# A change to a kernel

A Trainium2 kernel in raw Bass. Each change is traced through the code before it is run; then its result is given, and at the end why.

## The inputs

From the reference program:

~~~python
D_MODEL = 1024
BATCH = 1
SEQ = 256
DEPTH = 1
N_HEADS = 8
N_KV_HEADS = 2
HEAD_DIM = 64
WINDOW = 128
BLOCK = 128
ATTN_Q = N_HEADS * HEAD_DIM
ATTN_KV = N_KV_HEADS * HEAD_DIM
N_BUCKETS = 32
MAX_EXACT = N_BUCKETS // 2
MAX_DISTANCE = 128
GM_WIDTH = 512
GM_GROUPS = 4
GM_GROUP_DIM = GM_WIDTH // GM_GROUPS
GM_CHUNK = 128
IN_WIDTH = ATTN_Q + 2 * ATTN_KV + 2 * GM_WIDTH + 2 * D_MODEL
N_GROUPS = 4
EXPERTS_PER_GROUP = 8
N_EXPERTS = N_GROUPS * EXPERTS_PER_GROUP
TOP_K = 2
D_EXPERT = 512
MOE_BLOCK = 128
EPS = 1e-6
NEG = -1e30
DEPTH_2 = 2
CHUNK = 64
CONV_CH = 512
CONV_WIDTH = 3
GLA_HEADS = 4
GLA_DK = 64
GLA_DV = 128
GLA_KW = GLA_HEADS * GLA_DK
GLA_VW = GLA_HEADS * GLA_DV
GATE_RANK = 16
GATE_NORMALIZER = 16.0
GATE_LOG_MIN = -1.0
MIX_WIDTH = CONV_CH + GLA_VW
IN_WIDTH_2 = 3 * CONV_CH + 2 * GLA_KW + 2 * GLA_VW + GATE_RANK
D_FF = 2816
N_EXPERTS_2 = 8
D_FF_EXPERT = 2816
N_DENSE = (DEPTH_2 + 1) // 2
N_MOE = DEPTH_2 // 2
LN_EPS = 1e-5
RMS_EPS = 1e-6
def setup_inputs(seed=0):
    out = dict(first_inputs(seed))
    for name, value in second_inputs(seed + 1).items():
        if name != "x":
            out[name + "_2"] = value
    return out
def setup_inputs(seed=0):
    import zlib
    import numpy as np
    out = dict(_drawn_inputs(seed))
    spreads = {}
    factors = {'sinks': 4.456,
     'gm_ln_g': 3.038,
     'gm_ln_b': 2.764,
     'b_router_g': 8.0,
     'b_router_e': 3.885,
     'gk_b_2': 7.548,
     'gla_norm_w_2': 5.591}
    for name, (base, spread) in spreads.items():
        noise = np.random.default_rng([zlib.crc32(name.encode()), seed]).standard_normal(out[name].shape)
        drawn = base * np.exp(spread * noise) if base else spread * noise
        out[name] = jnp.asarray(drawn.astype(out[name].dtype))
    for name, factor in factors.items():
        out[name] = (out[name] * factor).astype(out[name].dtype)
    return out
~~~

## The kernel

This version passes the check below. Parts that the changes do not touch are left out, as marked.

~~~python
from contextlib import ExitStack
import math
import numpy as np
import concourse.bass as bass
from concourse import mybir
F32 = mybir.dt.float32
I32 = mybir.dt.int32
ALU = mybir.AluOpType
ACT = mybir.ActivationFunctionType
AX = mybir.AxisListType.X
P = 128
HALF = 64
D = 1024
KD = D // P
T = 256
TT = T // P
CH = 512
# ... lines 18 to 20 left out
HEADS, HD, GROUP_HEADS = 8, 64, 4
# ... lines 22 to 26 left out
LN_EPS = 1e-5
NG, EG = 4, 8
NE1 = NG * EG
F1 = 512
NE2 = 8
# ... lines 32 to 41 left out
ADA_CHUNKS = 6 * D // CH
SIDE1 = (0, 1, 2, 3, 0, 1, 2)
SIDE2 = (0, 1, 2, 3, 0, 1, 2, 3, 0)
# ... lines 45 to 47 left out
ALPHA = 4.0 ** 0.25
SH1, SC1, G1, SH2, SC2, G2 = range(6)
# ... lines 50 to 57 left out
class Count:
    def __init__(self, sem):
        self.sem, self.n = sem, 0
# ... lines 61 to 77 left out
def build(nc, a, out):
    with ExitStack() as ctx:
        def sb(name, shape, dt=F32):
            return ctx.enter_context(nc.sbuf_tensor(name, shape, dt))
        def sem(name):
            return ctx.enter_context(nc.semaphore(name))
# ... lines 84 to 86 left out
        tok = sb("tok", [P, TT, D])
        gB = sb("gB", [P, 2, D])
        rowB = sb("rowB", [P, 2, D])
# ... lines 90 to 105 left out
        w_router2 = sb("w_router2", [P, KD, NE2])
# ... lines 107 to 113 left out
        stat = sb("stat", [P, 128])
        newton = sb("newton", [P, 24])
        rt = sb("rt", [P, 320])
        vecC = rt[0:7 * KD, 0:P]
        rev = sb("rev", [P, NE1])
# ... lines 119 to 124 stand in the diff
        strict = sb("strict", [P, P])
        band_mask = sb("band_mask", [P, 2, P])
# ... lines 127 to 185 left out
        h_tok = view(3072, TT, D)
        xT = view(5120, KD, SL)
        y_slot = view(6144, D)
# ... lines 189 to 191 left out
        yT = view(7936, KD, CAP2)
        ada_w = view(3072, 2, KD, CH)
        ada_part = view(11264, 2, CH)
        ps = ctx.enter_context(nc.psum_tensor("ps", [P, 8, CH], F32))
        ring_full = [sem(f"ring_full{i}") for i in range(SLOTS)]
        ring_free = sem("ring_free")
        gate_piece = [sem(f"gate_piece{i}") for i in range(PIECES)]
        up_block = sem("up_block")
        down_piece = [sem(f"down_piece{i}") for i in range(PIECES)]
        tail_full = {n: sem(f"tail_{n}") for n in ("gate", "up", "down")}
        unit_free, tail_free = sem("unit_free"), sem("tail_free")
        v_full, v_free, a_full, a_free = sem("v_full"), sem("v_free"), sem("a_full"), sem("a_free")
        PH = [{n: sem(f"{n}_{ph}") for n in ("gate_full", "up_full", "silu_done", "hid_ready", "y_free", "y_full",
# ... lines 205 to 210 stand in the diff
        got_layer, got_gains = sem("got_layer"), sem("got_gains")
        stored = sem("stored")
        consts_step, first_consts, masks_ready, consts_ready = (
            sem(s) for s in ("consts_step", "first_consts", "masks_ready", "consts_ready"))
        got_rel, got_sinks = sem("got_rel"), sem("got_sinks")
        dist_ready, reached_ready = sem("dist_ready"), sem("reached_ready")
        act_step = sem("act_step")
        quads_ready = sem("quads_ready")
        names = ("cols_ready", "gate_cols", "tokens_normed", "hT_ready", "qkv_ready", "vn_ready", "scores_ready",
                 "probs_ready", "pT_ready", "ya_ready", "yb_ready", "merged_ready", "rows_used",
                 "router_logits", "glow_ready", "gk_abs", "gk_exp1", "gk_ready", "gla_in", "gla_scores",
                 "states_ready", "o_normed", "mix_ready", "sink_ready", "dve_step", "layer_used", "x_ready", "mod_read", "scale_ready", "chosen_ready", "fits_ready", "x_normed", "conv_ready")
        S = {s: Count(sem(s)) for s in names}
        H = {s: c.sem for s, c in S.items()}
        silu_c, exps_done, sink_exp, gk_e, gk_l, router_exp = (
            sem(s) for s in ("silu_c", "exps_done", "sink_exp", "gk_e", "gk_l", "router_exp"))
# ... lines 227 to 229 left out
        def slot(s, kt, cols):
            return ring[:, s, 0:kt * cols].rearrange("p (k n) -> p k n", k=kt)
        MOE1_SEQ = ADA_CHUNKS + 8 + 4 + 9
        FFN_SEQ = MOE1_SEQ + 3 * NE1 + 3 + 8
# ... lines 234 to 237 left out
        down_w = slot(moe2_slot(2), CH // P, D)
        tail_gate_w = ring[:, moe2_slot(3), 0:KD * TAIL].rearrange("p (k n) -> p k n", k=KD)
        tail_up_w = ring[:, moe2_slot(3), KD * TAIL:2 * KD * TAIL].rearrange("p (k n) -> p k n", k=KD)
# ... lines 241 to 246 stand in the diff
        A_HT = [A_FIRST - 4 - 3, A_FIRST + 24]
        A_MIX = [A_FIRST + 12 * layer for layer in range(2)]
        W_OUT_CUTS = [(0, 512), (512, 1024)]
        @block.sync
        def _(sp):
            r = Ring()
            def load(parts):
                s, _, free = r.take(len(parts))
                if free is not None:
                    sp.wait_ge(ring_free, free)
                at = 0
                for src in parts:
                    kt, n = src.shape[1], src.shape[2]
                    sp.dma_start(ring[:, s, at:at + kt * n].rearrange("p (k n) -> p k n", k=kt), src)\
# ... lines 261 to 267 left out
            def load_at(at, i, j, src):
                s, _, free = at(i, j)
                kt, n = src.shape[1], src.shape[2]
                sp.wait_ge(ring_free, free)
                sp.dma_start(slot(s, kt, n), src).then_inc(ring_full[s], 16)
# ... lines 273 to 278 left out
            def small(dst, src, got):
                sp.dma_start(dst, src, allow_slow_non_contiguous=True).then_inc(got, 16)
# ... lines 281 to 308 left out
            for layer in range(2):
# ... lines 310 to 313 left out
                if layer == 0:
# ... lines 315 to 317 left out
                    def load_chunk(c):
                        if c < 2:
                            sp.wait_ge(H["mix_ready"], 2)
                        else:
                            sp.wait_ge(ada_step, KD * (c - 1))
# ... lines 323 to 337 left out
            def load_unit(e, c0, waits):
                gate, up, down = expert_cols(wg, e, c0, CH), expert_cols(wu, e, c0, CH), expert_rows(wd, e, c0, CH)
                for p in range(PIECES):
                    sp.wait_ge(*waits(p))
                    sp.dma_start(gate_w[:, KP * p:KP * (p + 1), :], gate[:, KP * p:KP * (p + 1), :])\
                      .then_inc(gate_piece[p], 16)
                sp.wait_ge(*waits(PIECES))
                for p in range(PIECES):
                    sp.dma_start(up_w[:, KP * p:KP * (p + 1), :], up[:, KP * p:KP * (p + 1), :])\
                      .then_inc(up_block, 16)
                for f in range(PIECES):
                    sp.wait_ge(*waits(PIECES + 1 + f))
                    sp.dma_start(down_w[:, f:f + 1, :], down[:, f:f + 1, :]).then_inc(down_piece[f], 16)
            def load_tail(e, waits):
                c0 = UNITS * CH
                sp.wait_ge(*waits[0])
                sp.dma_start(tail_gate_w, expert_cols(wg, e, c0, TAIL)).then_inc(tail_full["gate"], 16)
                sp.wait_ge(*waits[1])
                sp.dma_start(tail_up_w, expert_cols(wu, e, c0, TAIL)).then_inc(tail_full["up"], 16)
                sp.wait_ge(*waits[2])
                sp.dma_start(tail_down_w, expert_rows(wd, e, c0, TAIL)).then_inc(tail_full["down"], 16)
# ... lines 359 to 364 left out
            more_units(0)
            with sp.Fori(1, NE2) as e:
# ... lines 367 to 375 stand in the diff
            def const(ins, wait=True):
                n[0] += 1
                ins.then_inc(consts_step, 1)
                if wait:
                    pool.wait_ge(consts_step, n[0])
            const(pool.memset(ident[:, :], 0.0))
            const(pool.affine_select(out=ident[:, :], in_=ident[:, :], compare_op=ALU.not_equal, fill=1.0, base=0,
                                     pattern=[[-1, P]], channel_multiplier=1), wait=False)
            const(pool.memset(ones[:, :], 1.0), wait=False)
# ... lines 385 to 393 left out
            const(pool.memset(starts[:, 0:1], -3e38), wait=False)
            for b, s in enumerate(bucket_starts()[MAX_EXACT - 1:]):
                const(pool.memset(starts[:, b + MAX_EXACT:b + MAX_EXACT + 1], s), wait=False)
# ... lines 397 to 404 left out
            for part, (sign, base) in enumerate(((-1, 0), (1, -1))):
                const(pool.affine_select(out=band_mask[:, part, :], in_=band_mask[:, part, :],
                                         compare_op=ALU.is_ge, fill=NEG, base=base,
                                         pattern=[[sign, P]], channel_multiplier=-sign), wait=False)
            pool.wait_ge(consts_step, n[0])
            pool.memset(stat[:, 118:119], 1.0).then_inc(masks_ready, 1)
            pool.dma_start(rowB[:, 0, 0:512], a["gm_ln_g"][0].partition_broadcast(P)).then_inc(got_rows, 16)
            pool.dma_start(rowB[:, 0, 512:1024], a["gm_ln_b"][0].partition_broadcast(P)).then_inc(got_rows, 16)
# ... lines 413 to 421 left out
            const(pool.iota(rev[:, :], [[-1, NE1]], base=NE1, channel_multiplier=0, allow_small_or_imprecise_dtypes=True),
                  wait=False)
            pool.wait_ge(consts_step, n[0])
            pool.memset(stat[:, 127:128], 1.0).then_inc(consts_ready, 1)
            pool.wait_ge(H["rows_used"], 1)
            pool.dma_start(rowB[:, 0, :], a["final_g"].partition_broadcast(P)).then_inc(got_rows, 16)
            def clear(layer):
                pool.wait_ge(H["hT_ready"], 2 + 4 * layer)
                pool.wait_ge(a_free, A_HT[layer])
                pool.memset(tok[:, :, :], 0.0).then_inc(cleared, 1)
                pool.memset(y_slot, 0.0).then_inc(cleared, 1)
                pool.memset(pickT, 0.0).then_inc(cleared, 1)
                if layer:
                    pool.memset(yT, 0.0).then_inc(cleared, 1)
            def load_rows(n, one, two):
                pool.wait_ge(H["rows_used"], n)
                for i, v in enumerate((one, two)):
                    pool.dma_start(rowB[:, i, :], v.partition_broadcast(P)).then_inc(got_rows, 16)
# ... lines 440 to 446 left out
        def _(act):
            def load(dst, src, s):
                act.dma_start(dst, src, allow_slow_non_contiguous=True).then_inc(s, 16)
# ... lines 450 to 480 left out
            def sec(s, m=0):
                return modT[:, m, s * KD:(s + 1) * KD]
            def ada_copies(m, c0, c1):
                for c in range(c0, c1):
                    bank = group()
                    act.activation(ada_rows[m, c], ps[:, bank, :], ACT.Copy).then_inc(a_free, 1)
# ... lines 487 to 552 left out
            def second_experts():
# ... lines 554 to 556 left out
                with act.If(flag == 1):
                    with act.Fori(0, NE2) as i:
# ... lines 559 to 565 left out
                with act.Else():
                    with act.Fori(0, NE2) as i:
                        dense_silu(q, i, S2)
            def tokens(spans):
                for t in range(TT):
                    for half in range(2):
                        bank = group()
                        dst, src = h_tok[:, t, half * CH:(half + 1) * CH], ps[:, bank, :]
                        if spans:
                            q = CH // KD
                            dst = h_tok[:, t, :].rearrange("p (k q) -> p q k", k=KD)[:, half * q:(half + 1) * q, :]
                            src = src.rearrange("p (q k) -> p q k", k=KD)
                        act.activation(dst, src, ACT.Copy).then_inc(a_free, 1)
            act.wait_ge(H["scale_ready"], 2)
            transposed(sec(SH2))
            tokens(True)
            act.wait_ge(H["router_logits"], 1)
            act.activation(rt[:, 96:104], rt[:, 80:88], ACT.Exp).then_inc(router_exp, 1)
            act.wait_ge(H["router_logits"], 2)
# ... lines 585 to 594 stand in the diff
                act.activation(gku, gku, ACT.Ln).then_inc(gk_l, 1)
                bank = group()
# ... lines 597 to 621 left out
        def _(dve):
            nv, nf = [0], [0]
            def step(ins, name="dve_step", wait=True):
                c = S[name]
                c.n += 1
                ins.then_inc(c.sem, 1)
                if wait:
                    dve.wait_ge(c.sem, c.n)
                return ins
# ... lines 631 to 635 left out
            def freed(ins):
                ins.then_inc(v_free, 1)
            def freed_wait(ins):
                ins.then_inc(v_free, 1)
                dve.wait_ge(v_free, nv[0])
# ... lines 641 to 670 left out
            step(dve.tensor_tensor(prev, prev, strict[:, :], ALU.mult), wait=False)
            step(dve.scalar_tensor_tensor(out=cur, in0=strict[:, :], scalar=1.0, in1=cur, op0=ALU.subtract, op1=ALU.mult))
            dve.tensor_tensor(prev, prev, cur, ALU.subtract).then_inc(dist_ready, 1)
# ... lines 674 to 678 left out
            def gates(m, one):
                for g in range(2):
                    for half in range(2):
                        b = group()
                        freed_wait(dve.tensor_scalar(gB[:, g, half * CH:(half + 1) * CH], ps[:, b, :], one, None, ALU.add))
            def bucket_table():
                b = group()
                dve.tensor_tensor(table[:, :, :], ps[:, b, 0:HEADS].unsqueeze(1).to_broadcast([P, QUAD, HEADS]),
                                  quad_mask[:, :].unsqueeze(2).to_broadcast([P, QUAD, HEADS]), ALU.mult)\
                   .then_inc(v_free, 1)
# ... lines 689 to 707 left out
            rows_got = 0
            def rstd(dst, src, mul, eps):
                n = src.shape[1]
                v, bits, t = (newton[:, 8 * i:8 * i + n] for i in range(3))
                step(dve.tensor_scalar(v, src, mul, eps, ALU.mult, ALU.add))
                step(dve.tensor_scalar(bits.bitcast(I32), v.bitcast(I32), 1, None, ALU.arith_shift_right))
                step(dve.tensor_scalar(dst.bitcast(I32), bits.bitcast(I32), -1.0, float(0x5f3759df),
                                       ALU.mult, ALU.add))
                for _ in range(3):
                    step(dve.tensor_tensor(t, dst, dst, ALU.mult))
                    step(dve.scalar_tensor_tensor(out=t, in0=t, scalar=-0.5, in1=v, op0=ALU.mult, op1=ALU.mult))
                    step(dve.scalar_tensor_tensor(out=dst, in0=t, scalar=1.5, in1=dst, op0=ALU.add, op1=ALU.mult))
# ... lines 720 to 727 left out
            def transposed(scale, shift):
# ... lines 729 to 734 left out
                dve.wait_ge(v_free, nv[0])
                step(dve.memset(stat[:, 122:123], 0.0), "hT_ready", wait=False)
            def sec(s, m=0):
                return modT[:, m, s * KD:(s + 1) * KD]
# ... lines 739 to 746 left out
            def ada_columns(m, c0, c1):
                b = group()
                freed(dve.tensor_tensor(modT[:, m, 4 * c0:4 * c1], ps[:, b, 0:4 * (c1 - c0)],
                                        (colA, colB)[m][:, 4 * c0:4 * c1], ALU.add))
# ... lines 751 to 783 left out
            def stats(v, t, i):
                at = 84 + 12 * t + 6 * i
                return dve.bn_stats(stat[:, at:at + 6], v[:, t, i * 512:(i + 1) * 512])
            def layer_norm(w, v, eps, done="dve_step"):
                m = w // 512
                for t in range(TT):
                    ins = dve.bn_aggr(stat[:, 108 + 2 * t:110 + 2 * t], stat[:, 84 + 12 * t:84 + 12 * t + 6 * m]
                                      .rearrange("p (a b) -> p a b", b=6))
                step(ins)
                step(dve.tensor_copy(stat[:, 80:82], stat[:, 108:112].rearrange("p (a b) -> p a b", b=2)[:, :, 1]))
                rstd(stat[:, 82:84], stat[:, 80:82], 1.0, eps)
                for t in range(TT):
                    step(dve.tensor_scalar(v[:, t, :], v[:, t, :], stat[:, 108 + 2 * t:109 + 2 * t],
                                           stat[:, 82 + t:83 + t], ALU.subtract, ALU.mult), done, wait=t == TT - 1)
# ... lines 798 to 847 left out
            for g in range(6):
# ... lines 849 to 851 left out
                step(dve.tensor_tensor(pg, pg, stat[:, 32 + st:32 + st + nh].unsqueeze(2)
                                       .to_broadcast([P, nh, CH // nh]), ALU.mult), "probs_ready", wait=False)
            for g in range(6):
                b = group()
                freed_wait(dve.tensor_copy(pT[:, g, :], ps[:, b, :]))
                step(dve.memset(stat[:, 126:127], 0.0), "pT_ready", wait=False)
# ... lines 858 to 860 left out
            dve.wait_ge(v_free, nv[0])
            step(dve.memset(stat[:, 120:121], 0.0), "ya_ready", wait=False)
# ... lines 863 to 870 left out
            def gated_sum(g, keep, cuts):
                for c0, c1 in cuts:
                    for t in range(TT):
                        b = group()
                        freed_wait(dve.tensor_tensor(tok[:, t, c0:c1], ps[:, b, 0:c1 - c0], gB[:, g, c0:c1], ALU.mult))
                        step(dve.scalar_tensor_tensor(out=x[:, t, c0:c1], in0=x[:, t, c0:c1], scalar=keep,
                                                      in1=tok[:, t, c0:c1], op0=ALU.mult, op1=ALU.add))
            def normed_sum(t, half, bank, gate):
                cols = slice(half * CH, (half + 1) * CH)
# ... lines 880 to 882 left out
                step(stats(x, t, half), wait=t == half == 1)
            gated_sum(0, 1.0, [(0, 512), (512, 1024)])
            step(rms(tok), "tokens_normed", wait=False)
# ... lines 886 to 920 left out
            step(dve.tensor_tensor(rt[:, 310:312], m2, m1, ALU.subtract), "router_logits", wait=False)
            step(dve.tensor_tensor(chosen_by[:, :, 0:NE1], first, second, ALU.add), "chosen_ready", wait=False)
# ... lines 923 to 931 left out
            def slots(layer, ne, cap, extra):
                if layer:
                    step(dve.memset(ps[:, 4:6, 0:4 * CAP2], 0.0), wait=False)
                b = group()
                step(dve.memset(slot_of[:, :, ne:ne + extra], -1.0), wait=False)
# ... lines 937 to 966 left out
            def dense_sum(q, downs, e, weight):
                dve.wait_ge(*downs)
                for t in range(TT):
                    for half in range(2):
                        dst = tok[:, t, half * CH:(half + 1) * CH]
                        ins = dve.scalar_tensor_tensor(out=dst, in0=ps[:, 2 * t + half, :], scalar=weight(t),
                                                       in1=dst, op0=ALU.mult, op1=ALU.add)
                ins.then_inc(q["y_free"], 1)
                dve.wait_ge(q["y_free"], e + 1)
            def weight_of(e):
                return lambda t: combine[:, t, bass.ds(e, 1)]
            def side(q, banks, i, k):
                dve.wait_ge(q["side_full"], i * len(banks) + (len(banks) + k + 1))
                return banks[k]
            def side_free(q, banks, ins, i, k):
                ins.then_inc(q["side_free"], 1)
                dve.wait_ge(q["side_free"], i * len(banks) + (len(banks) + k + 1))
# ... lines 984 to 993 left out
            def dispatched(q, banks, i, k, width):
                for c in range(2):
# ... lines 996 to 1007 stand in the diff
                                                    .rearrange("p (a b) -> p a b", a=TT)), i, k)
            def slot_product(q, i, per, j, n):
# ... lines 1010 to 1013 left out
            def first_slots(q, cap):
                width = EPG1 * cap
                build_picks(q, 0, EPG1, cap)
                dve.memset(stat[:, 126:127], 0.0).then_inc(q["side_free"], 5)
                dispatched(q, SIDE1, -1, 5, width)
                dve.memset(stat[:, 127:128], 0.0).then_inc(q["y_free"], 1)
                with dve.Fori(0, NE1 // 2) as i:
                    slot_product(q, i, 2, 0, F1 // P * cap)
                    combined(q, SIDE1, i, 0)
                    picked(q, SIDE1, i, 4, width)
                    build_picks(q, i + 1, EPG1, cap)
                    slot_product(q, i, 2, 1, F1 // P * cap)
# ... lines 1026 to 1034 stand in the diff
                    dve.wait_ge(q["side_full"], j + 1)
                    dve.tensor_copy(hT[:, 2 * j:2 * j + 2, :], ps[:, j, :].rearrange("p (k n) -> p k n", k=2))\
                       .then_inc(q["side_free"], 1)
                with dve.Fori(0, NE1 // 2) as i:
                    for j in range(per):
# ... lines 1040 to 1045 stand in the diff
                    return [slot_of[:, t, bass.ds(g, 1)] for t in range(TT)]
                def build_pick(g):
                    for t, place in enumerate(place_of(g)):
# ... lines 1049 to 1060 left out
                def slotted(i):
                    for half in range(2):
                        b = side(q, SIDE2, i, half)
                        side_free(q, SIDE2, dve.tensor_copy(y_slot[0:cap, half * CH:(half + 1) * CH], ps[0:cap, b, :]),
                                  i, half)
                build_pick(0)
                build_pickw(0)
# ... lines 1068 to 1073 stand in the diff
                        for h in range(2):
                            product(i * (UNITS + 1) + u + 1, i * halves + u * 2 + (h + 1), h * 2 * cap, 2 * cap,
                                    UP_BANKS[h])
                    slotted(i)
                    product(i * (UNITS + 1) + (UNITS + 1), i * halves + halves, 0, TAIL // P * cap, UP_BANKS[0])
                    combined(q, SIDE2, i, 2)
                    picked(q, SIDE2, i, 6, cap)
                    build_pickw(i + 1)
# ... lines 1082 to 1099 stand in the diff
                    first_slots(PH[0], CAP1)
                with dve.Else():
                    first_all(PH[0])
            def second_experts():
                flag = dve.value_load(fits[0:1, 1:2], min_val=0, max_val=1)
                with dve.If(flag == 1):
                    second_slots(PH[2], CAP2)
# ... lines 1107 to 1126 stand in the diff
                b = group()
                freed_wait(dve.tensor_copy(glT, ps[0:16, b, 0:T]))
                step(dve.memset(stat[:, 124:125], 0.0), "glow_ready", wait=False)
                rows_got += 16 if layer == 0 else 32
                dve.wait_ge(got_rows, rows_got)
                dve.wait_ge(a_free, A_MIX[layer] + 2)
                affine(x, rowB[:, 0, :], None if layer == 0 else rowB[:, 1, :])
                step(dve.memset(stat[:, 121:122], 0.0), "rows_used")
                for dst in (q2T, k2T, k_tok):
                    b = group()
                    freed_wait(dve.tensor_copy(dst, bank2(b)))
                b = group()
                dve.wait_ge(got_layer, 64 * (layer + 1))
                freed_wait(dve.tensor_tensor(gk, bank2(b), gkbB[:, :].unsqueeze(1).to_broadcast([P, 2, T]), ALU.add))
# ... lines 1141 to 1145 left out
                step(dve.scalar_tensor_tensor(out=gk, in0=gk, scalar=0.0, in1=gku, op0=ALU.min, op1=ALU.subtract))
# ... lines 1147 to 1154 left out
                step(dve.scalar_tensor_tensor(out=q2T, in0=q2T, scalar=DK ** -0.5, in1=ebT, op0=ALU.mult, op1=ALU.mult),
                     wait=False)
                step(dve.tensor_tensor(k2T, k2T, enbT, ALU.mult), wait=False)
# ... lines 1158 to 1162 left out
                step(dve.memset(stat[:, 125:126], 0.0), "gla_scores", wait=False)
# ... lines 1164 to 1173 left out
                step(dve.memset(stat[:, 126:127], 0.0), "states_ready", wait=False)
# ... lines 1175 to 1207 left out
                for t in range(TT):
                    step(dve.tensor_tensor(o8[:, GH * t:GH * t + GH, :], o8[:, GH * t:GH * t + GH, :],
                                           stat[:, 8 + GH * t:8 + GH * t + GH].unsqueeze(2).to_broadcast([P, GH, DV]),
                                           ALU.mult), "o_normed", wait=False)
                step(dve.memset(stat[:, 121:122], 0.0), "layer_used")
                for t in range(TT):
                    b = group()
                    freed_wait(dve.tensor_copy(ygT[:, :, t * P:(t + 1) * P], bank4(b)))
                    step(dve.memset(stat[:, 120:121], 0.0), "ya_ready", wait=False)
# ... lines 1217 to 1222 left out
                def gain_x():
                    nonlocal rows_got
                    rows_got += 32
                    dve.wait_ge(got_rows, rows_got)
                    affine(x, rowB[:, 0, :], rowB[:, 1, :])
                    step(dve.memset(stat[:, 121:122], 0.0), "rows_used")
                layer_norm(D, x, LN_EPS, "x_normed")
# ... lines 1230 to 1234 left out
                if layer == 0:
                    step(dve.memset(stat[:, 124:125], 0.0), "mix_ready")
                    gain_x()
# ... lines 1238 to 1247 left out
                    layer_norm(D, x, LN_EPS, "x_normed")
                    dve.wait_ge(ada_cols, ADA_CHUNKS)
# ... lines 1250 to 1256 stand in the diff
                    step(dve.tensor_tensor(rt[:, 16:18], m2, m1, ALU.subtract), wait=False)
                    step(dve.memset(rt[:, 18:32], 0.0), "router_logits", wait=False)
                    step(dve.tensor_tensor(chosen_by[:, :, 0:NE2], r2(160, 8), r2(176, 8), ALU.add), "chosen_ready",
                         wait=False)
# ... lines 1261 to 1265 left out
                    step(dve.tensor_tensor(r2(160, 8), r2(160, 8), w1.unsqueeze(2).to_broadcast([P, 2, 8]), ALU.mult))
                    step(dve.tensor_tensor(r2(176, 8), r2(176, 8), w2.unsqueeze(2).to_broadcast([P, 2, 8]), ALU.mult))
                    step(dve.tensor_tensor(combine[:, :, 0:8], r2(160, 8), r2(176, 8), ALU.add))
# ... lines 1269 to 1283 stand in the diff
            nv, na = [0], [0]
            owed = [0]
# ... lines 1286 to 1300 left out
            def free(n=1, to=ring_free):
                assert not owed[0]
                owed[0], owed_to[0] = n, to
            def gv_():
                if nv[0] >= 4:
                    pe.wait_ge(v_free, nv[0] - 3)
                nv[0] += 1
                return (nv[0] - 1) % 4
# ... lines 1309 to 1323 left out
            pe.transpose(ps[:, gv_(), 0:104], vecA, ident[0:104, 0:104]).then_inc(v_full, 1)
            pe.transpose(ps[:, gv_(), 0:96], vecB, ident[0:96, 0:96]).then_inc(v_full, 1)
            pe.wait_ge(got_spatial, 16)
            for t in range(2):
                transposes(lambda j: prob[:, 0, (2 * t + j) * P:(2 * t + j + 1) * P], 2, P, gv_()).then_inc(v_full, 1)
            row_group = {}
            def ada_product(m, c):
                s = take()
                bank = ga_()
                for half in range(2):
                    for g in range(4):
                        k = 4 * half + g
                        last = mm(ps[32 * g:32 * g + 32, bank, :], csT[:, m, k:k + 1].to_broadcast([P, 32]),
                                  slot(s, KD, CH)[:, k, :], start=(half == 0), stop=(half == 1))
                last.then_inc(a_full, 1)
                free()
                row_group[m, c] = na[0]
            def ada_turn(m, c, bank, at):
                pe.wait_ge(a_free, row_group[m, c])
                for f in range(4):
                    for h in range(2):
                        lo = f * P + h * HALF
                        last = mm(ps[h * HALF:(h + 1) * HALF, bank, at + f:at + f + 1], ada_rows[m, c][:, lo:lo + HALF],
                                  quad_sum[:, :], start=True, stop=True)
                return last
# ... lines 1349 to 1405 left out
            pe.wait_ge(v_free, nv[0])
# ... lines 1407 to 1411 left out
            ada_turn(0, 1, bank, 4).then_inc(v_full, 1)
# ... lines 1413 to 1417 left out
            ada_turn(0, 3, bank, 4).then_inc(v_full, 1)
# ... lines 1419 to 1504 left out
            for blk in range(2):
                pe.wait_ge(H["pT_ready"], 2 + 4 * blk)
                bank = gv_()
                for hd in range(HEADS):
                    base, kv = HD * (hd % 2), hd // GROUP_HEADS
                    dst = ps[base:base + HD, bank, (hd // 2) * P:(hd // 2 + 1) * P]
# ... lines 1511 to 1572 left out
            def ada_columns(c):
                pe.wait_ge(ada_step, KD * (c + 1))
                for f in range(4):
                    for h in range(2):
                        lo = f * P + h * HALF
                        last = mm(ps[h * HALF:(h + 1) * HALF, 6, 4 * c + f:4 * c + f + 1],
                                  ada_part[:, c % 2, lo:lo + HALF], ones[:, 0:1], start=True, stop=True)
                last.then_inc(ada_cols, 1)
# ... lines 1581 to 1674 left out
            def first_slots(q, at, cap):
                width, kf = EPG1 * cap, F1 // P
                first_dispatch(q, SIDE1, 5, width)
                with pe.Fori(0, NE1 // 2) as i:
# ... lines 1679 to 1681 left out
                    pe.wait_ge(q["y_free"], i + 1)
# ... lines 1683 to 1698 left out
                pe.wait_ge(q["y_free"], NE1 // 2 + 1)
                combine_(q, SIDE1, NE1 // 2, 0, width)
                pe.wait_ge(q["side_free"], 7 * (NE1 // 2 + 1) + 4)
            def second_slots(q, cap):
# ... lines 1703 to 1726 left out
                def unit(i, u):
# ... lines 1728 to 1739 left out
                    pe.wait_ge(q["y_free"], i * 2 + 1)
# ... lines 1741 to 1745 left out
                def turned(i):
                    pe.wait_ge(q["y_free"], i * 2 + 1)
# ... lines 1748 to 1774 left out
                pe.wait_ge(q["side_free"], 9 * NE2 + 11)
                combine_(q, SIDE2, NE2, 2, cap)
                pe.wait_ge(q["side_free"], 9 * (NE2 + 1) + 6)
            def settled():
                assert not owed[0]
                pe.wait_ge(v_free, nv[0])
# ... lines 1781 to 1790 left out
            def second_experts():
                assert r.seq == MOE2_SEQ
# ... lines 1793 to 1798 left out
            def find_slots(layer, ne):
# ... lines 1800 to 1806 left out
                bank = gv_()
# ... lines 1808 to 1810 left out
                    last = mm(ps[:, bank, at:at + ne], m1[:, :], chosen_by[:, 1, 0:ne], start=False, stop=True)
                last.then_inc(v_full, 1)
# ... lines 1813 to 1828 stand in the diff
                def features():
                    s = take()
                    for g in range(2):
                        feature_major(slot(s, KD, CH), h_rhs, (2 * g, 2 * g + 1), gv_()).then_inc(v_full, 1)
# ... lines 1833 to 1835 left out
                for g in range(2):
                    feature_major(w, h_rhs, (2 * g, 2 * g + 1), gv_()).then_inc(v_full, 1)
                bank = gv_()
# ... lines 1839 to 1842 left out
                bank = gv_()
# ... lines 1844 to 1860 left out
                for t in range(TT):
                    token_major(h_lhs, slot(s, KD, CH), t, 0, CH, gv_()).then_inc(v_full, 1)
# ... lines 1863 to 1909 left out
                banks = [[ga_() for _ in cuts] for t in range(TT)]
# ... lines 1911 to 1915 left out
                for t in range(TT):
                    pe.wait_ge(H["o_normed"], 2 * layer + t + 1)
                    transposes(lambda j: o_tok[:, t, j * P:(j + 1) * P], 4, P, gv_()).then_inc(v_full, 1)
# ... lines 1919 to 1928 left out
                if layer == 0:
                    pe.wait_ge(H["mix_ready"], 2)
                    pe.wait_ge(v_free, nv[0])
# ... lines 1932 to 1960 left out
                    pe.wait_ge(PH[1]["y_free"], 1)
# ... lines 1962 to 1986 left out
~~~

## The check

Each version is built for the chip and then run in the instruction-level simulator with its race detector on. The run must end, and the outputs must be finite and agree with the reference within bounds. A version can fail by a data race, a semaphore race, a deadlock, NaN or inf, wrong values, a read of memory that it has not written, or a refusal by the build. The simulator fills memory that was never written with NaN and refuses most reads of bytes that still belong to an earlier tile.

## Change 1, to the kernel above

~~~diff
--- before.py
+++ after.py
@@ -119,6 +119,7 @@
         combine = sb("combine", [P, TT, NE1 + EPG1])
         slot_of = sb("slot_of", [P, TT, NE1 + EPG1])
         chosen_by = sb("chosen_by", [P, TT, NE1])
+        gate_col = sb("gate_col", [P, KD])
         fits = sb("fits", [P, 2], I32)
         iota = sb("iota", [P, SL])
         ones = sb("ones", [P, P])
@@ -205,6 +206,7 @@
                                              "side_full", "side_free", "pick_ready")}
               for ph in ("moe1", "ffn", "moe2")]
         ada_step, ada_cols, cleared = (sem(s) for s in ("ada_step", "ada_cols", "cleared"))
+        x_summed, x_gained, tile_ready = sem("x_summed"), sem("x_gained"), sem("tile_ready")
         ada_full = [sem(f"ada_full{i}") for i in range(2)]
         got_x, got_vec, got_pos, got_spatial, got_router, got_rows = (
             sem(s) for s in ("got_x", "got_vec", "got_pos", "got_spatial", "got_router", "got_rows"))
@@ -241,6 +243,7 @@
         tail_down_w = slot(moe2_slot(4), TAIL // P, D)
         C_IN2 = [(1536, 2048), (0, 512), (2048, 2560), (512, 1024), (1024, 1536), (2560, 3072)]
         SPREAD_GROUP = [2 + i + 2 * (i >= 8) for i in range(16)]
+        ROWS_LN2 = 32 + 16 + 4 * 32 - 32
         A_GV = 4 + 2 + 4 + 16
         A_GB = A_GV + 2 * ADA_CHUNKS - 8
         A_FIRST = 2 + 12 + 2 + 4 + 2 * ADA_CHUNKS + 16
@@ -367,9 +370,10 @@
                 load_unit(e, 0, lambda j: (unit_free, e * (FREES * UNITS) + (j + 1 - FREES)))
                 load_tail(e, [(tail_free, e * 2 - 1), (tail_free, e * 2), (PH[2]["y_full"], e)])
                 more_units(e)
-            sp.wait_ge(H["x_ready"], 1)
-            sp.dma_start(out[0].rearrange("(t p) d -> p t d", p=P), x[:, :, :]).then_inc(stored, 16)
-            sp.wait_ge(stored, 16)
+            for t in range(TT):
+                sp.wait_ge(tile_ready, t + 1)
+                sp.dma_start(out[0][t * P:(t + 1) * P, :], x[:, t, :]).then_inc(stored, 16)
+            sp.wait_ge(stored, 16 * TT)
         @block.gpsimd
         def _(pool):
             n = [0]
@@ -585,10 +589,11 @@
             act.activation(rt[:, 312:314], rt[:, 310:312], ACT.Exp).then_inc(router_exp, 1)
             act.wait_ge(H["mix_ready"], 1)
             first_experts()
-            ada_copies(1, 9, ADA_CHUNKS)
             for layer in range(2):
                 act.wait_ge(H["scale_ready"], 3 + 2 * layer)
                 transposed(shift_col)
+                if layer == 0:
+                    ada_copies(1, 9, ADA_CHUNKS)
                 act.wait_ge(H["gk_abs"], layer + 1)
                 act.activation(gku, gku, ACT.Exp).then_inc(gk_e, 1)
                 act.wait_ge(H["gk_exp1"], layer + 1)
@@ -996,12 +1001,14 @@
                     b = side(q, banks, i, k + c)
                     side_free(q, banks, dve.tensor_copy(xT[:, 4 * c:4 * c + 4, 0:width],
                                                         ps[:, b, 0:4 * width].rearrange("p (a b) -> p a b", a=4)), i, k + c)
-            def combined(q, banks, i, k):
+            def combined(q, banks, i, k, last=False):
                 for c in range(4):
                     t, half = c // 2, c % 2
                     b = side(q, banks, i, k + c)
-                    dst = tok[:, t, half * CH:(half + 1) * CH]
+                    dst = x[:, t, half * CH:(half + 1) * CH]
                     side_free(q, banks, dve.tensor_tensor(dst, dst, ps[:, b, :], ALU.add), i, k + c)
+                    if last:
+                        stats(x, t, half)
             def picked(q, banks, i, k, width):
                 b = side(q, banks, i, k)
                 side_free(q, banks, dve.tensor_copy(pickT[0:width, :, :], ps[0:width, b, 0:TT * P]
@@ -1026,9 +1033,17 @@
                     dispatched(q, SIDE1, i, 5, width)
                     dve.wait_ge(ring_free, i * 6 + (MOE1_SEQ + 6))
                     for half in range(2):
-                        ins = dve.tensor_copy(y_slot[0:width, half * CH:(half + 1) * CH], ps[0:width, 4 + half, :])
+                        cols = slice(half * CH, (half + 1) * CH)
+                        ins = dve.tensor_tensor(y_slot[0:width, cols], ps[0:width, 4 + half, :], gB[0:width, 1, cols], ALU.mult)
                     ins.then_inc(q["y_free"], 1)
                 combined(q, SIDE1, NE1 // 2, 0)
+            def gated_tok(q, n, done):
+                dve.wait_ge(q["y_free"], n)
+                for t in range(TT):
+                    dve.tensor_tensor(tok[:, t, :], tok[:, t, :], gB[:, 1, :], ALU.mult).then_inc(x_summed, 1)
+                    dve.wait_ge(x_summed, done + 2 * t + 1)
+                    dve.tensor_tensor(x[:, t, :], x[:, t, :], tok[:, t, :], ALU.add).then_inc(x_summed, 1)
+                dve.wait_ge(x_summed, done + 2 * TT)
             def first_all(q):
                 per = 2 * F1 // FU
                 for j in range(4):
@@ -1040,6 +1055,24 @@
                         dense_product(q, i, per, j, j // 2, j % 2)
                     for a_ in range(2):
                         dense_sum(q, (ring_free, i * 6 + (MOE1_SEQ + 5 + a_)), i * 2 + a_, weight_of(i * 2 + a_))
+                gated_tok(q, NE1, 0)
+            def gained_x():
+                dve.wait_ge(got_rows, ROWS_LN2)
+                n = 0
+                for one, two, op in ((rowB[:, 0, :], None, ALU.mult), (rowB[:, 1, :], ALPHA, ALU.add)):
+                    for t in range(TT):
+                        if two is None:
+                            ins = dve.tensor_tensor(x[:, t, :], x[:, t, :], one, op)
+                        else:
+                            dve.wait_ge(x_gained, t + 1)
+                            ins = dve.tensor_tensor(x[:, t, :], x[:, t, :], one, op)
+                        ins.then_inc(x_gained, 1)
+                for t in range(TT):
+                    dve.wait_ge(x_gained, TT + t + 1)
+                    ins = dve.tensor_scalar(x[:, t, :], x[:, t, :], ALPHA, None, ALU.mult)
+                    ins.then_inc(x_gained, 1)
+                dve.wait_ge(x_gained, 3 * TT)
+                dve.memset(stat[:, 124:125], 0.0).then_inc(H["rows_used"], 1)
             def second_slots(q, cap):
                 halves = 2 * UNITS + 1
                 def place_of(g):
@@ -1068,6 +1101,7 @@
                 dve.memset(stat[:, 126:127], 0.0).then_inc(q["side_free"], 7)
                 dispatched(q, SIDE2, -1, 7, cap)
                 dve.memset(stat[:, 127:128], 0.0).then_inc(q["y_free"], 1)
+                gained_x()
                 with dve.Fori(0, NE2) as i:
                     build_pick(i + 1)
                     with dve.Fori(0, UNITS) as u:
@@ -1082,18 +1116,24 @@
                     dispatched(q, SIDE2, i, 7, cap)
                     dve.wait_ge(q["y_full"], i + 1)
                     for half in range(2):
-                        ins = dve.tensor_copy(yT[:, 4 * half:4 * half + 4, :],
-                                              ps[:, 4 + half, 0:4 * cap].rearrange("p (a b) -> p a b", a=4))
+                        ks = slice(4 * half, 4 * half + 4)
+                        ins = dve.tensor_tensor(yT[:, ks, :], ps[:, 4 + half, 0:4 * cap].rearrange("p (a b) -> p a b", a=4),
+                                                gate_col[:, ks].unsqueeze(2).to_broadcast([P, 4, cap]), ALU.mult)
                     ins.then_inc(q["y_free"], 1)
                     dve.wait_ge(q["y_free"], i * 2 + 2)
                     dve.memset(ps[:, 4:6, 0:4 * cap], 0.0).then_inc(q["y_free"], 1)
                 slotted(NE2)
-                combined(q, SIDE2, NE2, 2)
+                combined(q, SIDE2, NE2, 2, True)
             def second_all(q):
+                gained_x()
                 with dve.Fori(0, NE2) as i:
                     for j in range(S2):
                         dense_product(q, i, S2, j, j // 2, j % 2)
                     dense_sum(q, (q["y_full"], i + 1), i, weight_of(i))
+                gated_tok(q, NE2, 0)
+                for t in range(TT):
+                    for half in range(2):
+                        stats(x, t, half)
             def first_experts():
                 flag = dve.value_load(fits[0:1, 0:1], min_val=0, max_val=1)
                 with dve.If(flag == 1):
@@ -1107,20 +1147,14 @@
                 with dve.Else():
                     second_all(PH[2])
             first_experts()
-            def gated_ffn(keep):
-                for t in range(TT):
-                    step(dve.tensor_tensor(tok[:, t, :], tok[:, t, :], gB[:, 1, :], ALU.mult))
-                    step(dve.scalar_tensor_tensor(out=x[:, t, :], in0=x[:, t, :], scalar=keep, in1=tok[:, t, :],
-                                                  op0=ALU.mult, op1=ALU.add))
-            gated_ffn(1.0)
             ins = rms(x)
             step(ins, "x_normed", wait=False)
             step(dve.memset(stat[:, 126:127], 0.0), "x_normed")
-            ada_columns(1, 8, ADA_CHUNKS)
-            dve.wait_ge(v_free, nv[0])
             for layer in range(2):
                 if layer == 0:
                     modulate(colC[:, 0, :], None, SC1, SH1, 1)
+                    ada_columns(1, 8, ADA_CHUNKS)
+                    dve.wait_ge(v_free, nv[0])
                 else:
                     modulate(colC[:, 3, :], colC[:, 4, :], SC1, SH1, 2)
                 step(dve.memset(stat[:, 123:124], 0.0), "gate_cols", wait=False)
@@ -1250,7 +1284,9 @@
                     step(dve.tensor_tensor(modT[:, 2, :], ps[:, 6, 0:48], colB[:, 48:96], ALU.add))
                     dve.memset(stat[:, 122:123], 0.0).then_inc(PH[1]["y_free"], 1)
                 else:
-                    gain_x()
+                    assert rows_got + 32 == ROWS_LN2
+                    rows_got += 32
+                    step(dve.tensor_scalar(gate_col[:, :], sec(G2, 2), 1.0, None, ALU.add))
                     b = group()
                     freed_wait(dve.tensor_copy(r2(0, 8), ps[:, b, 0:16].rearrange("p (a b) -> p a b", a=2)))
                     top2(r2(0, 8), r2(160, 8), r2(176, 8), m1, m2, sc2, NE2)
@@ -1269,15 +1305,22 @@
                     slots(1, NE2, CAP2, EPG2)
                     dve.wait_ge(cleared, 7)
                     step(dve.memset(stat[:, 120:121], 0.0), "mix_ready")
+                    S["rows_used"].n += 1
                     second_experts()
-                    gated_ffn(ALPHA)
                     for t in range(TT):
-                        for half in range(2):
-                            ins = stats(x, t, half)
+                        ins = dve.bn_aggr(stat[:, 108 + 2 * t:110 + 2 * t], stat[:, 84 + 12 * t:96 + 12 * t]
+                                          .rearrange("p (a b) -> p a b", b=6))
                     step(ins)
-                    layer_norm(D, x, LN_EPS)
-                    gain_x()
-                    step(dve.memset(stat[:, 121:122], 0.0), "x_ready")
+                    rows_got += 32
+                    dve.wait_ge(got_rows, rows_got)
+                    for t in range(TT):
+                        step(dve.scalar_tensor_tensor(out=x[:, t, :], in0=x[:, t, :], scalar=stat[:, 108 + 2 * t:109 + 2 * t],
+                                                      in1=rowB[:, 0, :], op0=ALU.subtract, op1=ALU.mult), wait=False)
+                    step(dve.tensor_copy(stat[:, 80:82], stat[:, 108:112].rearrange("p (a b) -> p a b", b=2)[:, :, 1]))
+                    rstd(stat[:, 82:84], stat[:, 80:82], 1.0, LN_EPS)
+                    for t in range(TT):
+                        dve.scalar_tensor_tensor(out=x[:, t, :], in0=x[:, t, :], scalar=stat[:, 82 + t:83 + t],
+                                                 in1=rowB[:, 1, :], op0=ALU.mult, op1=ALU.add).then_inc(tile_ready, 1)
         @block.tensor
         def _(pe):
             r = Ring()
@@ -1813,16 +1856,17 @@
             find_slots(0, NE1)
             pe.wait_ge(H["mix_ready"], 1)
             first_experts()
-            ada_product(1, 9)
-            bank = gv_()
-            ada_turn(1, 8, bank, 0)
-            ada_product(1, 10)
-            ada_product(1, 11)
-            for c in range(9, ADA_CHUNKS):
-                last = ada_turn(1, c, bank, 4 * (c - 8))
-            last.then_inc(v_full, 1)
             for layer in range(2):
                 token_transposes(x, 1 + 4 * layer)
+                if layer == 0:
+                    ada_product(1, 9)
+                    bank = gv_()
+                    ada_turn(1, 8, bank, 0)
+                    ada_product(1, 10)
+                    ada_product(1, 11)
+                    for c in range(9, ADA_CHUNKS):
+                        last = ada_turn(1, c, bank, 4 * (c - 8))
+                    last.then_inc(v_full, 1)
                 hT_ready(3 + 2 * layer)
                 pe.wait_ge(got_layer, 64 * (layer + 1))
                 feature_major(glow_w, h_rhs, (0,), gv_(), cols=lambda f: 0, m=16).then_inc(v_full, 1)
~~~

### Trace

1. Hunks in order.
 - `gate_col` [P, KD]: 32 bytes per partition.
 - Semaphores `x_summed`, `x_gained`, `tile_ready`.
 - `ROWS_LN2` = 32+16+128-32 = 144.
 - SP stores `out` in two tiles on `tile_ready`; `stored` ends at 32.
 - ACT moves `ada_copies(1, 9, ...)` behind `transposed`.
 - `combined` adds into `x`, optionally followed by `stats`.
 - `y_slot` is scaled by `gB`, and `gated_tok` serves the dense branch.
 - `gained_x` runs inside the second experts.
 - `yT` is scaled by `gate_col`.
 - `gated_ffn` is removed, and DVE `ada_columns(1, 8, ...)` moves behind `modulate`.
 - Layer 1's `gain_x()` becomes an assert plus `gate_col`.
 - The tail becomes `bn_aggr`, a fused affine and `tile_ready`.
 - PE moves its ada products behind `token_transposes`.

2. Store. DVE increments `tile_ready` on each of the two final writes of `x[:, t, :]`; SP waits for 1, then 2. Each DMA reads only its own tile, and the engine is a strict FIFO, so count t+1 means tile t. `stored` reaches 16*2 = 32, the value awaited.

3. Moved ada work. Are the banks still taken in the same order on both sides? PE: transposes of `x`, then `ada_product(1, 9)`, the `gv_()` bank, products 10 and 11, turns. ACT: `transposed`, then three copies. DVE: `modulate`, then `ada_columns`. The bodies of `modulate` and `token_transposes` are left out, so their group use cannot be checked. `row_group[m, c] = na[0]` follows the new order by itself. The total of `a_free` before layer 0's mix is unchanged, so `A_MIX` holds. `modulate` reads sections SC1 and SH1, chunks 0 to 3, not chunks 8 to 11 which move. Nothing printed breaks.

4. Row counts. `rows_got`: 32 (gm), 48 (layer 0 affine), 80 (layer 0 `gain_x`), 112 (layer 1 affine). The assert reads 112 + 32 = 144. The tail then waits 176, which is 32+16+128. `H["rows_used"]` gets one run-time increment in either branch through `gained_x`, and `S["rows_used"].n += 1` keeps the host count level.

5. Could the later increment of `rows_used` deadlock? It now follows `dve.wait_ge(cleared, 7)`, which needs pool's `clear(1)`. If pool issued its last `load_rows` ahead of `clear(1)`, a cycle would form. The order of these calls is in the left-out lines 440 to 446, so it remains a risk only.

6. `gained_x` by hand. Loop 1 raises `x_gained` to 1, 2. The add waits 1, then 2, and raises it to 3, 4. The scale waits 3, then 4, and raises it to 6; the last wait is 6. Each wait names the write of its own tile. Only then does `combined` touch `x`. The value is ALPHA*(x*g + b), what `gated_ffn(ALPHA)` started from.

7. Sums into `x`. In `combined`, each add is followed by the wait in `side_free`, so the next read of that half of `x` is ordered. Per trip c: t = 0,0,1,1 and half = 0,1,0,1. `y_slot` takes one PSUM input and `gB[0:width, 1, cols]` from SBUF at partition 0; the Trainium skill's page on PSUM allows VectorE at most one tensor input from PSUM, and there is one. For `yT`, `gate_col[:, ks]` is broadcast over `cap`; modT column 4c+f holds feature 128*(4c+f)+p, in line with blocks of 128. `gate_col` is written by a waiting `step` before the experts run. The constant 1.0 against the left-out call of `gates` cannot be compared.

8. Dense branches. `gated_tok(q, NE1, 0)` takes `x_summed` to 4. `gated_tok(q, NE2, 0)` also starts from 0: if both dense branches ran, its waits 1, 3, 4 would be met by old counts. Which branches run depends on the routing, so this is possible, not certain.

9. The new statistics. In the last `combined(q, SIDE2, NE2, 2, True)`:
 c = 0: add to x[0, half 0], wait, `stats(x, 0, 0)` writes stat[84:90].
 c = 1: add, wait, stats writes stat[90:96].
 c = 2: add, wait, stats writes stat[96:102].
 c = 3: add, wait, `stats(x, 1, 1)` writes stat[102:108].
 The `stats` calls have no `then_inc`. The wait of trip c+1 sits on a later DVE instruction, so it covers the stats of trip c by in-order execution. After trip 3 no such wait exists.

10. What comes next on DVE? `combined` returns, the `If` ends, then
 `ins = dve.bn_aggr(stat[:, 108 + 2 * t:110 + 2 * t], stat[:, 84 + 12 * t:96 + 12 * t]...`
 t = 0 reads stat[84:96], whose writers the waits of c = 1 and c = 2 cover. t = 1 reads stat[96:108], which includes stat[102:108] from the unsignalled `stats(x, 1, 1)`. Is there a wait between? `rows_got += 32` and `dve.wait_ge(got_rows, rows_got)` come only after `step(ins)`, and `got_rows` is raised by DMAs anyway. None stands in between.

11. Does the engine's own order close it? The Trainium skill's VectorE page states that the DRAIN does not make a same-engine read-after-write safe without a semaphore; it adds that one intervening DVE op removed the stale read on silicon. One op, `bn_aggr` for t = 0, does intervene, so a chip might return right numbers. That measurement is not a wait, however. The removed code had `ins = stats(x, t, half)` and `step(ins)`, which signalled and waited on the last stats before `layer_norm` aggregated. `normed_sum` does it too: `step(stats(x, t, half), wait=t == half == 1)`. The change drops exactly that edge.

12. Dense variant: `second_all` ends with four bare `stats(x, t, half)`. All four come after the last wait in `gated_tok`, so `bn_aggr` for t = 0 follows its writers unordered as well. Both branches carry the hole, so it does not depend on the routing.

13. Rest of the tail. `step(ins)` waits before the means at stat[108:112] are read. The two subtract-and-scale writes of `x` are covered by the wait on the following `tensor_copy`. `rstd` waits inside, and the last op reads stat[82:84] after that. The algebra (x-mean)*g*rstd + b is right.

14. Weighing. The certain fault is the read of stat[102:108] by `bn_aggr` with nothing ordering it after `stats(x, 1, 1)`. The reuse of `x_summed` (step 8) and the unseen pool order (step 5) are only possible. The forecast is a data race on `stat`, with the doubt that the detector may accept adjacent DVE instructions in queue order.

Verdict before the run: it fails with a data race (chance of passing: 27 in 100).

### Result

The version failed with a data race.

~~~text
RaceCondition: Single-core race (core 0)
READ(stat) without proper synchronization with prior op WRITE(stat) which is DVE instruction #1290, but this READ is only synchronized with DVE instructions through #1289.
Prior Instruction I-3190 : DVE BNStats wait:S[side_free_moe2]>=87 out=[dt.float32@stat_set+102:[[128, 128], [1, 6]]] in=[dt.float32@x_set+1536:[[2048, 128], [1, 512]]] 
Current Instruction I-3301 : DVE BNStatsAggregate out=[dt.float32@stat_set+110:[[128, 128], [1, 2]]] in=[dt.float32@stat_set+96:[[128, 128], [1, 12]]]  update:S[dve_step]++1
~~~

## Trying a fix

Steps 9 and 10 found it: write #1290 is the last `stats(x, 1, 1)` into stat[102:108], and the wait for `side_free_moe2` covers only #1289. Step 12 found the dense branch alike, so one signalled, awaited step after the branches join serves both.

~~~diff
--- before.py
+++ after.py
@@ -1308,4 +1308,5 @@
                     S["rows_used"].n += 1
                     second_experts()
+                    step(dve.memset(stat[:, 124:125], 0.0))
                     for t in range(TT):
                         ins = dve.bn_aggr(stat[:, 108 + 2 * t:110 + 2 * t], stat[:, 84 + 12 * t:96 + 12 * t]
~~~

The memset comes after every `stats` call on the same engine, so awaiting its `dve_step` increment covers #1290 before either `bn_aggr`. It runs once outside the branches, so host and run-time counts agree, and column 124 was last written before waits already passed. What remains is a fault hidden behind the first: the value of `gate_col` against the left-out call of `gates`, or the rest of the tail. Chance of passing: 85 in 100.

The patched version passed the check.

The run confirms that one signalled, awaited `memset` after the join orders the last `stats` before `bn_aggr`; the patched version was not run on a chip. The patch cures the fault at the price of one extra DVE instruction, and keeps the whole change. The message came from the `combined` branch, so the dense branch is not shown tested. `x_summed` is still to be mended: both dense branches count it from 0.

## Why change 1 failed

The VectorE page gives the rule: DRAIN does not make a same-engine read-after-write safe. Before the change, `ins = stats(x, t, half)` and `step(ins)` put a signal and a wait between the last statistics and the `bn_aggr` in `layer_norm`.

Whether a chip is harmed is unclear: the page measured stale reads between consecutive DVE ops and says one intervening op removed them. Here `bn_aggr` for t = 0 intervenes, but this pair was not measured.

The trace in hindsight. Steps 9 to 11 decided it, and the message confirms the pair. The result settles step 14's doubt: the checker does not accept queue order for this pair. The run got past the second experts to I-3301, so step 5's worry did not stop it. Steps 3, 5 and 7 rested partly on left-out lines and said so. The message does not show step 12's dense hole. Step 8's reuse of `x_summed` did not show either, and the patched version still has it.

To carry over. To check when writes, such as those of `bn_stats`, move into a loop whose waits precede them: that the last write, or a later compute instruction on its engine, has an increment and a wait before the read, here `bn_aggr`, or that an explicit drain stands between; waits in later trips cover only the earlier ones.
